# Producing the rounded high half of each projection weight block on the scalar engine instead of by a casting DMA

A Trainium2 kernel in raw Bass, reviewed for correctness before it was run.

## The reference

~~~python
import math
import jax, jax.numpy as jnp
from jax import lax
import numpy as np
D_MODEL = 1024
BATCH = 1
SEQ = 512
DEPTH = 1
DEC_BATCH = 8
DEC_SEQ = 1
PAST_LEN = 4096
PAGE_SIZE = 128
PLE_DIM = 256
A_WIDTH = D_MODEL
A_GROUPS = 8
A_GROUP_DIM = A_WIDTH // A_GROUPS
A_CHUNK = 128
GLA_HEADS = 4
GLA_DK = D_MODEL // 2 // GLA_HEADS
GLA_DV = D_MODEL // GLA_HEADS
GLA_RANK = 16
GLA_TAU = 16.0
GLA_CHUNK = 16
PEER_HEADS = 8
PEER_NKEYS = 128
PEER_N = PEER_NKEYS * PEER_NKEYS
PEER_DKEY = 256
PEER_TOPK = 16
PEER_BLOCK = 128
DEEPNORM_ALPHA = (2.0 * DEPTH) ** 0.25
DEEPNORM_BETA = (8.0 * DEPTH) ** -0.25
LN_EPS = 1e-5
IN_SIZES = (A_WIDTH, A_WIDTH, GLA_HEADS * GLA_DK, GLA_HEADS * GLA_DK, GLA_HEADS * GLA_DV, GLA_HEADS * GLA_DV, GLA_RANK, D_MODEL, D_MODEL)
IN_COLS = sum(IN_SIZES)
kernel_name = 'hybrid_gmlp_gla_peer_decoder_step'
def _layernorm(x, g, b):
    xf = x.astype(jnp.float32)
    mu = jnp.mean(xf, axis=-1, keepdims=True)
    var = jnp.mean(jnp.square(xf - mu), axis=-1, keepdims=True)
    return ((xf - mu) * lax.rsqrt(var + LN_EPS) * g + b).astype(x.dtype)
def _chunk_spatial_gate(u, v, w_s, b_s):
    bsz, L, _ = v.shape
    c = min(L, A_CHUNK)
    n = L // c
    mask = jnp.tril(jnp.ones((c, c), dtype=bool))
    w = jnp.where(mask, w_s[:, :c, :c], 0)
    vc = v.reshape(bsz, n, c, A_GROUPS, A_GROUP_DIM)
    z = jnp.einsum('gts,bnsgd->bntgd', w, vc) + b_s[:, :c].T[:, :, None]
    return u * z.reshape(bsz, L, A_WIDTH)
def _gla_chunk(S, qkvg):
    q, k, v, g = qkvg
    c = q.shape[1]
    b = jnp.cumsum(g, axis=1)
    o_inter = jnp.einsum('bthk,bhkv->bthv', q * jnp.exp(b), S)
    mask = jnp.tril(jnp.ones((c, c), dtype=bool))[None, :, :, None, None]
    diff = b[:, :, None] - b[:, None, :]
    decay = jnp.where(mask, jnp.exp(jnp.minimum(diff, 0.0)), 0.0)
    att = jnp.einsum('bthk,bshk,btshk->bhts', q, k, decay)
    o = o_inter + jnp.einsum('bhts,bshv->bthv', att, v)
    b_last = b[:, -1]
    S_new = jnp.exp(b_last)[..., None] * S + jnp.einsum('bshk,bshv->bhkv', k * jnp.exp(b_last[:, None] - b), v)
    return S_new, o
def _gla(q, k, v, g, S0):
    bsz, L = q.shape[:2]
    c = math.gcd(L, GLA_CHUNK)
    n = L // c
    def to_chunks(t):
        return jnp.moveaxis(t.reshape(bsz, n, c, *t.shape[2:]), 1, 0)
    S_fin, o = lax.scan(_gla_chunk, S0, (to_chunks(q), to_chunks(k), to_chunks(v), to_chunks(g)))
    o = jnp.moveaxis(o, 0, 1).reshape(bsz, L, GLA_HEADS, GLA_DV)
    return o, S_fin
def _peer(x, w_q, keys, u_tab, v_tab):
    bsz, L, d = x.shape
    T = bsz * L
    blk = math.gcd(T, PEER_BLOCK)
    half = PEER_DKEY // 2
    keys_f = keys.astype(jnp.float32)
    def block(xb):
        q = (xb @ w_q).reshape(blk, PEER_HEADS, 2, half).astype(jnp.float32)
        mu = jnp.mean(q, axis=-1, keepdims=True)
        q = (q - mu) * lax.rsqrt(jnp.mean(jnp.square(q - mu), axis=-1, keepdims=True) + LN_EPS)
        s = jnp.einsum('thpd,hpnd->thpn', q, keys_f)
        s1, i1 = lax.top_k(s[:, :, 0], PEER_TOPK)
        s2, i2 = lax.top_k(s[:, :, 1], PEER_TOPK)
        cand = (s1[..., :, None] + s2[..., None, :]).reshape(blk, PEER_HEADS, PEER_TOPK * PEER_TOPK)
        sc, ci = lax.top_k(cand, PEER_TOPK)
        e1 = jnp.take_along_axis(i1, ci // PEER_TOPK, axis=-1)
        e2 = jnp.take_along_axis(i2, ci % PEER_TOPK, axis=-1)
        idx = e1 * PEER_NKEYS + e2
        gate = jax.nn.softmax(sc, axis=-1)
        h = jax.nn.gelu(jnp.einsum('thkd,td->thk', u_tab[idx], xb).astype(jnp.float32))
        w = (gate * h).astype(xb.dtype)
        return jnp.einsum('thk,thkd->td', w, v_tab[idx])
    y = lax.map(block, x.reshape(T // blk, blk, d))
    return y.reshape(bsz, L, d)
def _layer(x, p, S0, w_in, w_s, b_s, ln_v_g, ln_v_b, w_gk, b_gk, gla_norm_g, w_br_a, w_br_b, w_o,
           ln1_g, ln1_b, peer_wq, peer_keys, peer_u, peer_v, ln2_g, ln2_b, w_pe, w_pg):
    bsz, L, _ = x.shape
    proj = x @ w_in
    splits = np.cumsum(IN_SIZES)[:-1].tolist()
    ua, va, q, k, v, r, gk_low, g_a, g_b = jnp.split(proj, splits, axis=-1)
    va_n = _layernorm(jax.nn.gelu(va), ln_v_g, ln_v_b)
    y_a = _chunk_spatial_gate(jax.nn.gelu(ua), va_n, w_s, b_s)
    qf = q.reshape(bsz, L, GLA_HEADS, GLA_DK).astype(jnp.float32) * (GLA_DK ** -0.5)
    kf = k.reshape(bsz, L, GLA_HEADS, GLA_DK).astype(jnp.float32)
    vf = v.reshape(bsz, L, GLA_HEADS, GLA_DV).astype(jnp.float32)
    log_a = jax.nn.log_sigmoid((gk_low @ w_gk + b_gk).astype(jnp.float32)).reshape(bsz, L, GLA_HEADS, GLA_DK) / GLA_TAU
    o, S_new = _gla(qf, kf, vf, log_a, S0.astype(jnp.float32))
    o = o * lax.rsqrt(jnp.mean(jnp.square(o), axis=-1, keepdims=True) + LN_EPS) * gla_norm_g.astype(jnp.float32)
    y_b = jax.nn.silu(r) * o.reshape(bsz, L, GLA_HEADS * GLA_DV).astype(x.dtype)
    m = jax.nn.sigmoid(g_a) * (y_a @ w_br_a) + jax.nn.sigmoid(g_b) * (y_b @ w_br_b)
    x1 = _layernorm(DEEPNORM_ALPHA * x + m @ w_o, ln1_g, ln1_b)
    x2 = _layernorm(DEEPNORM_ALPHA * x1 + _peer(x1, peer_wq, peer_keys, peer_u, peer_v), ln2_g, ln2_b)
    x3 = x2 + (p @ w_pe) * jax.nn.sigmoid(x2 @ w_pg)
    c = min(L, A_CHUNK)
    return x3, S_new, va_n[:, L - c:]
def setup_inputs(seed: int = 0) -> dict:
    key = jax.random.key(seed)
    ks = jax.random.split(key, 32)
    def nrm(k, shape, scale):
        return jax.random.normal(k, shape, jnp.float32) * scale
    return {
        'x_prompt': nrm(ks[0], (BATCH, SEQ, D_MODEL), 1.0),
        'x_sample': nrm(ks[1], (DEC_BATCH, DEC_SEQ, D_MODEL), 1.0),
        'state_gla': nrm(ks[2], (DEPTH, DEC_BATCH, GLA_HEADS, GLA_DK, GLA_DV), 0.5),
        'p_prompt': nrm(ks[3], (DEPTH, BATCH, SEQ, PLE_DIM), 1.0),
        'p_sample': nrm(ks[4], (DEPTH, DEC_BATCH, DEC_SEQ, PLE_DIM), 1.0),
        'w_in': nrm(ks[5], (DEPTH, D_MODEL, IN_COLS), D_MODEL ** -0.5),
        'w_s': nrm(ks[6], (DEPTH, A_GROUPS, A_CHUNK, A_CHUNK), A_CHUNK ** -0.5),
        'b_s': 1.0 + nrm(ks[7], (DEPTH, A_GROUPS, A_CHUNK), 0.1),
        'ln_v_g': 1.0 + nrm(ks[8], (DEPTH, A_WIDTH), 0.05),
        'ln_v_b': nrm(ks[9], (DEPTH, A_WIDTH), 0.02),
        'w_gk': nrm(ks[10], (DEPTH, GLA_RANK, GLA_HEADS * GLA_DK), GLA_RANK ** -0.5),
        'b_gk': nrm(ks[11], (DEPTH, GLA_HEADS * GLA_DK), 0.1),
        'gla_norm_g': 1.0 + nrm(ks[12], (DEPTH, GLA_DV), 0.05),
        'w_br_a': nrm(ks[13], (DEPTH, A_WIDTH, D_MODEL), A_WIDTH ** -0.5),
        'w_br_b': nrm(ks[14], (DEPTH, GLA_HEADS * GLA_DV, D_MODEL), (GLA_HEADS * GLA_DV) ** -0.5),
        'w_o': nrm(ks[15], (DEPTH, D_MODEL, D_MODEL), DEEPNORM_BETA * D_MODEL ** -0.5),
        'ln1_g': 1.0 + nrm(ks[16], (DEPTH, D_MODEL), 0.05),
        'ln1_b': nrm(ks[17], (DEPTH, D_MODEL), 0.02),
        'peer_wq': nrm(ks[18], (DEPTH, D_MODEL, PEER_HEADS * PEER_DKEY), D_MODEL ** -0.5),
        'peer_keys': nrm(ks[19], (DEPTH, PEER_HEADS, 2, PEER_NKEYS, PEER_DKEY // 2), (PEER_DKEY // 2) ** -0.5),
        'peer_u': nrm(ks[20], (DEPTH, PEER_N, D_MODEL), D_MODEL ** -0.5),
        'peer_v': nrm(ks[21], (DEPTH, PEER_N, D_MODEL), DEEPNORM_BETA),
        'ln2_g': 1.0 + nrm(ks[22], (DEPTH, D_MODEL), 0.05),
        'ln2_b': nrm(ks[23], (DEPTH, D_MODEL), 0.02),
        'w_pe': nrm(ks[24], (DEPTH, PLE_DIM, D_MODEL), PLE_DIM ** -0.5),
        'w_pg': nrm(ks[25], (DEPTH, D_MODEL, D_MODEL), D_MODEL ** -0.5),
    }
def reference(x_prompt, x_sample, state_gla, p_prompt, p_sample, w_in, w_s, b_s, ln_v_g, ln_v_b, w_gk, b_gk,
              gla_norm_g, w_br_a, w_br_b, w_o, ln1_g, ln1_b, peer_wq, peer_keys, peer_u, peer_v, ln2_g, ln2_b,
              w_pe, w_pg):
    yp, ys = x_prompt, x_sample
    gla_p, gla_s, cv_p, cv_s = [], [], [], []
    for i in range(DEPTH):
        params = (w_in[i], w_s[i], b_s[i], ln_v_g[i], ln_v_b[i], w_gk[i], b_gk[i], gla_norm_g[i], w_br_a[i],
                  w_br_b[i], w_o[i], ln1_g[i], ln1_b[i], peer_wq[i], peer_keys[i], peer_u[i], peer_v[i],
                  ln2_g[i], ln2_b[i], w_pe[i], w_pg[i])
        s0_prompt = jnp.zeros((x_prompt.shape[0], GLA_HEADS, GLA_DK, GLA_DV), jnp.float32)
        yp, sp, vp = _layer(yp, p_prompt[i], s0_prompt, *params)
        ys, ss, vs = _layer(ys, p_sample[i], state_gla[i], *params)
        gla_p.append(sp)
        gla_s.append(ss)
        cv_p.append(vp)
        cv_s.append(vs)
    return (yp, ys, jnp.stack(gla_p), jnp.stack(gla_s), jnp.stack(cv_p), jnp.stack(cv_s))
_drawn_inputs = setup_inputs
def setup_inputs(seed=0):
    import zlib
    import numpy as np
    out = dict(_drawn_inputs(seed))
    spreads = {}
    factors = {'ln_v_b': 2.857, 'ln2_b': 3.224}
    for name, (base, spread) in spreads.items():
        noise = np.random.default_rng([zlib.crc32(name.encode()), seed]).standard_normal(out[name].shape)
        drawn = base * np.exp(spread * noise) if base else spread * noise
        out[name] = __import__('jax').numpy.asarray(drawn.astype(out[name].dtype))
    for name, factor in factors.items():
        out[name] = (out[name] * factor).astype(out[name].dtype)
    return out
~~~

## The kernel before

This version passed the check below.

Parts that the change does not touch are left out, as marked.

~~~python
import math
from contextlib import ExitStack
import concourse.bass as bass
from concourse import mybir
F32 = mybir.dt.float32
F32R = mybir.dt.float32r
U32 = mybir.dt.uint32
ALU = mybir.AluOpType
ACT = mybir.ActivationFunctionType
AX = mybir.AxisListType
D = 1024
T, S = 512, 8
N = T + S
NT = T // 128
HALF = N // 2
KC = D // 128
G = 8
H, DK, DV, RANK = 4, 128, 256, 16
PH, NK, TOPK = 8, 128, 16
SLOTS = PH * TOPK
EPS = 1e-5
ALPHA = 2.0 ** 0.25
TAU = 16.0
NEG = -3.0e38
BC = 256
BLOCKS = [f"{name}{i}" for name, width in (("q", H * DK), ("k", H * DK), ("v", D), ("va", D), ("ua", D), ("r", D),
                                           ("ga", D), ("gb", D), ("bra", D), ("brb", D)) for i in range(width // BC)]
RING = 3
ROUTE_PARTS = 7
LEAD = 2
AHEAD = 4
UB, VB, DB = 5, 5, 6
ITERS = NT * PH
WO_AT = {1: -1, NT: 1, 2: 3, 3: 6}
FIRST_SAMPLE = 5
SAMPLE_DOTS_AT, SAMPLE_SUMS_AT = ITERS - 4, ITERS - 3
# ... lines 37 to 40 left out
def jobs():
    out = [(None, "low", 0)]
    for i, b in enumerate(BLOCKS):
        if b[:-1] in ("v", "va"):
            out += [(i, "natural", j) for j in range(NT + 1)]
        else:
            out += [(i, "columns", c) for c in range(BC // 128)]
        if b == "q1":
            out += [(None, "decay", h) for h in range(H)]
    return out
JOBS = jobs()
def done_with(name):
    return max(n for n, (b, _, _) in enumerate(JOBS) if b == BLOCKS.index(name)) + 1
BEFORE_GATES = done_with("r3")
BEFORE_BRANCH = done_with("gb3")
EARLY_GATES = done_with("ga2")
def decoder_step(nc, x_all, x_t, state, p_t, w_blk, w_gkl, w_gk, b_gk, ws_t, ws0, b_s, lnv_g, lnv_b, gn_g,
                 w_o, ln1_g, ln1_b, w_q, keys_t, u_tab, v_tab, ln2_g, ln2_b, w_pe, w_pg,
                 y_all, st_p, st_s, cv_p, cv_s):
    with ExitStack() as ctx:
        def sem(name):
            return ctx.enter_context(nc.semaphore(name))
        def tensor(name, shape, dt=F32):
            return ctx.enter_context(nc.sbuf_tensor(name, shape, dt))
        WORDS = 52224
# ... lines 66 to 69 left out
        def at(off, *shape, dtype=F32):
            n = math.prod(shape)
            assert off + n <= WORDS, (off, n)
            placed.append(off)
            t = nc.alloc_sbuf_tensor_at(f"at{off}_{len(placed)}", [128, *shape], dtype, offset=base + 4 * off)
            return t[(slice(None),) * (1 + len(shape))]
        BW, TW = 2 * KC * BC, KC * N
        O_ACT = RING * BW
        O_V = O_ACT + 4 * TW
        O_TMP = O_V + 2 * (NT + 1) * D
        w_hi, w_lo = ([at(BW * i + p * KC * BC, KC, BC, dtype=F32R) for i in range(RING)] for p in range(2))
        w_raw = [at(BW * i + KC * BC, KC, BC) for i in range(RING)]
        uaT, qkT, rT = (at(O_ACT + TW * i, KC, N) for i in range(1, 4))
        x_hi = at(O_ACT, KC, N, dtype=F32R)
# ... lines 84 to 141 left out
        abf = vals
        inds, abu = (tensor(n, [128, 2, TOPK], U32) for n in ("inds", "abu"))
        indf = tensor("indf", [128, 2, TOPK])
        top, ex, iota16 = (tensor(n, [128, TOPK]) for n in ("top", "ex", "iota16"))
        topi = tensor("topi", [128, TOPK], U32)
        iotau = tensor("iotau", [128, TOPK], U32)
        hraw, hact = (tensor(n, [128, 2, TOPK]) for n in ("hraw", "hact"))
        wgt = tensor("wgt", [128, 3, TOPK])
        bn, mv = tensor("bn", [128, 2, 6]), tensor("mv", [128, 2, 2])
        sd, rstd = tensor("sd", [128, 4]), tensor("rstd", [128, 4])
        soft = tensor("soft", [128, 3])
        ss = tensor("ss", [128, H])
        bgk, gng = tensor("bgk", [128, H]), tensor("gng", [128, 2])
        mid = tensor("mid", [128, NT, 2, H])
        fac = tensor("fac", [128, NT, H])
        egT = tensor("egT", [128, H, S])
        w00 = tensor("w00", [S, G])
        idxT = tensor("idxT", [SLOTS, S], U32)
        gateT, hS, aS = (tensor(n, [SLOTS, S]) for n in ("gateT", "hS", "aS"))
        wpad = tensor("wpad", [SLOTS, S, S])
        PJ = ctx.enter_context(nc.psum_tensor("PJ", [128, 2, 2, 512], F32))
        X = [ctx.enter_context(nc.psum_tensor(f"X{i}", [128, 1024], F32)) for i in range(2)]
        Y = PJ[:, 0, :, :]
        W = PJ[:, 1, :, :]
        sample_x1 = [X[0][:, :].rearrange("p (a b) -> p a b", a=2), W]
        RQ, RT = X[1][:, 0:512], X[1][:, 512:1024]
        small_in, row_in, gl_hi_ok, gl_raw_in, gl_ok, x_ok, x2_raw_in, x2_lo_ok = (sem(n) for n in (
            "small_in", "row_in", "gl_hi_ok", "gl_raw_in", "gl_ok", "x_ok", "x2_raw_in", "x2_lo_ok"))
        x_raw_in = [sem(f"x_raw_in{i}") for i in range(KC // 2)]
        x_hi_ok = sem("x_hi_ok")
        w_hi_in = [sem(f"w_hi_in{i}") for i in range(RING)]
        split_ok, ya_hi_ok, ya_lo_ok, yb_hi_ok, yb_lo_ok = (sem(n) for n in (
            "split_ok", "ya_hi_ok", "ya_lo_ok", "yb_hi_ok", "yb_lo_ok"))
        blk_in = [sem(f"blk_in{i}") for i in range(RING)]
        const_ok, cst_v = sem("const_ok"), sem("cst_v")
        pj_done, pj_act, pj_dve = sem("pj_done"), sem("pj_act"), sem("pj_dve")
        act_chain, dve_chain, pool_chain = sem("act_chain"), sem("dve_chain"), sem("pool_chain")
        soft_part, log_ok, mid_ok, e_ok, qk_ok = (sem(n) for n in ("soft_part", "log_ok", "mid_ok", "e_ok", "qk_ok"))
        var_ok, sd_ok, vn_ok = sem("var_ok"), sem("sd_ok"), sem("vn_ok")
        z_done, ya_ok = sem("z_done"), sem("ya_ok")
        att_done, att_ok, knat_ok, o_done, kv_done, s_ok = (sem(n) for n in (
            "att_done", "att_ok", "knat_ok", "o_done", "kv_done", "s_ok"))
        ss_ok, orms_ok, on_ok, ot_done, yb_ok = (sem(n) for n in ("ss_ok", "orms_ok", "on_ok", "ot_done", "yb_ok"))
        s0_in = [sem("s0_in0"), sem("s0_in1")]
        kpad_ok, outer_done, s0_new, os_done = (sem(n) for n in ("kpad_ok", "outer_done", "s0_new", "os_done"))
        cv_out, stp_out = sem("cv_out"), sem("stp_out")
        s0_out = [sem("s0_out0"), sem("s0_out1")]
        wo_in, ln1_in, keys_in, wpg_in, wpe_in, ln2_in = (sem(n) for n in (
            "wo_in", "ln1_in", "keys_in", "wpg_in", "wpe_in", "ln2_in"))
        xr_in = [sem(f"xr_in{j}") for j in range(NT + 1)]
        wq_in = [sem(f"wq_in{i}") for i in range(4)]
        pt_in = sem("pt_in")
        w_done, x1_ok, tr_done, x1t_ok = (sem(n) for n in ("w_done", "x1_ok", "tr_done", "x1t_ok"))
        q_done, rq_read, qn_ok, qt_done, qt_ok, s_done, route_ok, exp_in, exp_ok = (sem(n) for n in (
            "q_done", "rq_read", "qn_ok", "qt_done", "qt_ok", "s_done", "route_ok", "exp_in", "exp_ok"))
        u_in = [sem(f"u_in{i}") for i in range(UB)]
        v_in = [sem(f"v_in{i}") for i in range(VB)]
        u_used, h_ok, w_ok, diag_ok, v_used, y_done = (sem(n) for n in (
            "u_used", "h_ok", "w_ok", "diag_ok", "v_used", "y_done"))
        y_read, x2_ok, x2t_ok, g_done, g_ok, pe_done, x3_ok = (sem(n) for n in (
            "y_read", "x2_ok", "x2t_ok", "g_done", "g_ok", "pe_done", "x3_ok"))
# ... lines 203 to 210 left out
        def step(n):
            j, h = head_at(max(n, 0))
            ahead = head_at(n + LEAD) if n + LEAD < ITERS else None
            following = head_at(n + LEAD + 1) if n + LEAD + 1 < ITERS else None
            samples = (NT, (n - FIRST_SAMPLE) // 3) if n in range(FIRST_SAMPLE, FIRST_SAMPLE + 3 * PH, 3) else None
            out = []
            at_k = {"dots": 0, "sums": 0}
# ... lines 218 to 231 left out
            wide = [("wo", tile) for tile, at_step in WO_AT.items() if at_step == n]
            if h == 2 and j:
                wide = [("pg", j - 1)]
            if n == ITERS - 2:
                wide = [("pg", NT)]
            for w in wide:
                for part in range(4):
                    parts.insert(min(len(parts), 4 + 3 * part), (*w, part))
            parts = [("x1", tile, part) for tile, at_step in WO_AT.items() if at_step == n - 1
                     for part in range(4)] + parts
            if h == 3 and j:
                parts.append(("pe", j - 1, 3))
            if n == ITERS - 1:
                parts.append(("pe", NT, 3))
            if h == 1 and j:
                parts.insert(1, ("turn", "x2", j - 1))
            if n == FIRST_SAMPLE - 1:
                parts.insert(4, ("turn", "x1", NT))
            if h == 5 and j + 1 < NT:
                parts.insert(4, ("turn", "x1", j + 1))
            if n == ITERS - 2:
# ... lines 253 to 255 left out
            if n == SAMPLE_DOTS_AT:
                out += [("sample dot", b) for b in range(S)]
            if h == 0 and j:
                upto("dots", 1)
                for part in range(4):
# ... lines 261 to 266 left out
            d0, s0 = at_k["dots"], at_k["sums"]
            for i, part in enumerate(parts):
                out.append(part)
                f = (i + 1) / (len(parts) + 1)
                upto("sums", s0 + int((TOPK - s0) * f))
                upto("dots", min(TOPK, d0 + int((TOPK - d0) * f) + 1))
# ... lines 273 to 277 left out
        PLAN = whole("wo", 0) + whole("x1", 0) + [("turn", "x1", 0), ("q", 0, 0)]
# ... lines 279 to 282 left out
        def numbers(keys):
            return {k: n for n, k in enumerate(keys)}
        WIDE = numbers(e[:2] for e in PLAN if e[0] in ("wo", "pg", "pe") and e[2] == 3)
        TURN = numbers(e[1:] for e in PLAN if e[0] == "turn")
        ROUTE = numbers(e[1:3] for e in PLAN if e[0] == "q")
        X1 = numbers(e[1] for e in PLAN if e[0] == "x1" and e[2] == 0)
        X2 = numbers(e[1] for e in PLAN if e[0] == "x2" and e[2] == 0)
        SD = numbers([("va", j) for j in range(NT + 1)] + [("o", j) for j in range(NT + 1)]
                     + [e[:2] if e[0] != "route" else e[:3] for e in PLAN
                        if (e[0] in ("x1", "x2") and e[2] == 0) or (e[0] == "route" and e[3] == 0)])
        READ = numbers(e[:2] for e in PLAN if e[0] in ("x1", "x2") and e[2] == 0)
        LAST_X1 = list(X1)[-1]
# ... lines 295 to 298 left out
        U_SAMPLE, V_SAMPLE = (SAMPLE_DOTS_AT + 1) * TOPK, SAMPLE_SUMS_AT * TOPK
        @block.sync
        def _(sp):
# ... lines 302 to 305 left out
            def load_block(i):
                if i >= RING:
                    sp.wait_ge(pj_done, done_with(BLOCKS[i - RING]))
                sp.dma_start(w_raw[i % RING], w_blk[i]).then_inc(blk_in[i % RING], 16)
            load_block(0)
            sp.dma_start(wgk, w_gk).then_inc(small_in, 16)
            sp.dma_start(bgk[:, :], b_gk).then_inc(small_in, 16)
            for i in range(1, RING):
                load_block(i)
            sp.dma_start(wsT, ws_t).then_inc(row_in, 16)
# ... lines 316 to 318 left out
            sp.dma_start(gng[:, :], gn_g).then_inc(row_in, 16)
            for i in range(RING, BLOCKS.index("ga0") + RING):
                load_block(i)
                if i == RING + BLOCKS.index("k0"):
                    sp.dma_start(bsrow, b_s).then_inc(row_in, 16)
            sp.dma_start(S0[0], state[0]).then_inc(s0_in[0], 16)
# ... lines 325 to 334 left out
            for h in range(H):
# ... lines 336 to 338 left out
                if h + 2 < H:
                    sp.wait_ge(s0_out[h % 2], 16)
                    sp.dma_start(S0[h % 2], state[h + 2]).then_inc(s0_in[h % 2], 16)
            for i in range(BLOCKS.index("ga0") + RING, len(BLOCKS)):
                load_block(i)
            sp.wait_ge(yb_ok, NT + 1)
# ... lines 345 to 347 left out
            sp.dma_start(ln1g, ln1_g.partition_broadcast(128)).then_inc(ln1_in, 16)
            sp.wait_ge(pj_done, done_with("bra3"))
            for i in range(2):
                sp.dma_start(w_wide[i], w_o[i]).then_inc(wo_in, 16)
            for i in range(2):
                sp.wait_ge(pj_done, done_with(BLOCKS[len(BLOCKS) - RING + i]))
                sp.dma_start(wq[i], w_q[i]).then_inc(wq_in[i], 16)
            sp.wait_ge(pj_dve, len(JOBS) - BEFORE_BRANCH)
            sp.dma_start(ln1b, ln1_b.partition_broadcast(128)).then_inc(ln1_in, 16)
            for j in range(NT + 1):
                sp.dma_start(x1[0:rows(j), j, :], x_all[cols(j), :]).then_inc(xr_in[j], 16)
            sp.dma_start(keysT, keys_t).then_inc(keys_in, 16)
            for i in range(2, 4):
                sp.dma_start(wq[i], w_q[i]).then_inc(wq_in[i], 16)
            sp.wait_ge(w_done, WIDE["wo", LAST_X1] + 1)
            sp.dma_start(ln2g, ln2_g.partition_broadcast(128)).then_inc(ln2_in, 16)
            sp.dma_start(ln2b, ln2_b.partition_broadcast(128)).then_inc(ln2_in, 16)
            for i in range(2):
                sp.dma_start(w_wide[i], w_pg[i]).then_inc(wpg_in, 16)
            sp.dma_start(wpe, w_pe).then_inc(wpe_in, 16)
            order = list(X2)
            for i, j in enumerate(order):
                if i:
                    sp.wait_ge(w_done, WIDE["pe", order[i - 1]] + 1)
                sp.dma_start(pT[:, :, 0:rows(j)], p_t[:, :, cols(j)]).then_inc(pt_in, 16)
                sp.wait_ge(x3_ok, i + 1)
                sp.dma_start(y_all[cols(j), :], x1[0:rows(j), j, :]).then_inc(y_out, 16)
            sp.wait_ge(cv_out, 32)
            sp.wait_ge(y_out, 16 * (NT + 1))
        @block.gpsimd
        def _(pool):
            def load_high(i):
                if i >= RING:
                    pool.wait_ge(pj_done, done_with(BLOCKS[i - RING]))
                pool.dma_start(w_hi[i % RING], w_blk[i]).then_inc(w_hi_in[i % RING], 16)
            def low_part(i):
                pool.wait_ge(blk_in[i % RING], 16 * (i // RING + 1))
                pool.wait_ge(w_hi_in[i % RING], 16 * (i // RING + 1))
                pool.tensor_tensor(w_lo[i % RING], w_raw[i % RING], w_hi[i % RING], ALU.subtract).then_inc(split_ok, 1)
            load_high(0)
            low_part(0)
            for i in range(1, RING):
                load_high(i)
            pool.memset(ident[:, :], 0.0).then_inc(pool_chain, 1)
            pool.memset(mask, 1.0).then_inc(pool_chain, 1)
            pool.memset(ones, 1.0).then_inc(const_ok, 1)
            pool.memset(qpad, 0.0).then_inc(const_ok, 1)
            pool.memset(wpad[:, :, :], 0.0).then_inc(const_ok, 1)
            pool.iota(iotau[:, :], pattern=[[1, TOPK]], base=0, channel_multiplier=0).then_inc(pool_chain, 1)
            pool.wait_ge(pool_chain, 3)
            pool.tensor_copy(iota16[:, :], iotau[:, :]).then_inc(const_ok, 1)
            pool.affine_select(out=ident[:, :], in_=ident[:, :], compare_op=ALU.not_equal, fill=1.0, base=0,
                               pattern=[[-1, 128]], channel_multiplier=1).then_inc(const_ok, 1)
            pool.affine_select(out=mask, in_=mask, compare_op=ALU.is_ge, fill=0.0, base=0,
                               pattern=[[1, 128]], channel_multiplier=-1).then_inc(const_ok, 1)
            for i in range(1, RING):
                low_part(i)
            for i in range(RING, len(BLOCKS)):
                load_high(i)
                low_part(i)
                if i == BLOCKS.index("ga2"):
                    pool.wait_ge(x2_raw_in, 16)
                    pool.wait_ge(x_ok, KC // 2)
                    for p in range(2):
                        c = slice(p * KC // 2, (p + 1) * KC // 2)
                        pool.tensor_tensor(x_lo[1][:, c, :], x_raw[1][:, c, :], x_hi[:, c, :], ALU.subtract).then_inc(
                            x2_lo_ok, 1)
            def gather_u(m, rows_of):
                if m >= UB:
                    pool.wait_ge(u_used, m - UB + 1)
                pool.indirect_dma_start(ubuf[m % UB], None, u_tab, bass.IndirectOffsetOnAxis(rows_of, 0)).then_inc(
                    u_in[m % UB], 16)
            def gather_v(m, rows_of):
                if m >= VB:
                    pool.wait_ge(v_used, m - VB + 1)
                pool.indirect_dma_start(vbuf[m % VB], None, v_tab, bass.IndirectOffsetOnAxis(rows_of, 0)).then_inc(
                    v_in[m % VB], 16)
            pool.wait_ge(route_ok, 1)
            for k in range(TOPK):
                gather_u(u_number(0, k), idx[:, 0, k:k + 1])
            for n in range(ITERS):
                if n + 1 < ITERS:
                    pool.wait_ge(route_ok, ROUTE[(n + 1) // PH, (n + 1) % PH] + 1)
                if n == SAMPLE_DOTS_AT:
                    pool.wait_ge(it_ok, 2)
                    for b in range(S):
                        gather_u(U_SAMPLE + b, idxT[:, b:b + 1])
                if n == SAMPLE_SUMS_AT:
                    for b in range(S):
# ... lines 437 to 442 left out
        def _(act):
# ... lines 444 to 452 left out
            dest = {"q": (qkT, 0), "k": (qkT, 4), "ua": (uaT, 0), "r": (rT, 0), "ga": (gaT, 0), "gb": (gbT, 0)}
            func = {"q": ACT.Copy, "k": ACT.Copy, "ua": ACT.Gelu_apprx_tanh, "r": ACT.Silu,
                    "ga": ACT.Sigmoid, "gb": ACT.Sigmoid, "v": ACT.Copy, "va": ACT.Gelu_apprx_tanh}
            def evacuate(n):
                blk, kind, part = JOBS[n]
                act.wait_ge(pj_done, n + 1)
                half = PJ[:, n % 2, :, 0:HALF]
                if kind == "low":
                    act.activation(gkl.rearrange("p (a b) -> p a b", a=2), half[0:RANK], ACT.Copy).then_inc(pj_act, 1)
                elif kind == "decay":
                    act.activation(logT[:, part, :].rearrange("p (a b) -> p a b", a=2), half, ACT.Identity,
                                   bias=bgk[:, part:part + 1]).then_inc(pj_act, 1)
                elif kind == "columns":
                    name = BLOCKS[blk]
                    t, c0 = dest[name[:-1]]
                    c = c0 + BC // 128 * int(name[-1]) + part
                    act.activation(t[:, c, :].rearrange("p (a b) -> p a b", a=2), half, func[name[:-1]],
                                   scale=DK ** -0.5 if name[:-1] == "q" else 1.0).then_inc(pj_act, 1)
                else:
                    name = BLOCKS[blk]
                    t = vN if name[:-1] == "v" else vaN
                    c = BC * int(name[-1])
                    p = rows(part)
                    act.activation(t[0:p, part, c:c + BC], PJ[0:p, n % 2, 0, 0:BC], func[name[:-1]]).then_inc(pj_act, 1)
            def soft_logs():
                act.wait_ge(pj_act, n_log)
                tmp = rT[:, 0:H, :]
                link(act.activation(tmp, logT, ACT.Abs))
                link(act.activation(tmp, tmp, ACT.Exp, scale=-1.0))
                act.activation(tmp, tmp, ACT.Ln, bias=1.0).then_inc(soft_part, 1)
            def decays(j):
                if j < NT:
                    act.wait_ge(mid_ok, j + 1)
                    if j:
                        act.wait_ge(qk_ok, j)
                    for h in range(H):
                        act.activation(Ep[:, h, :], logT[:, h, cols(j)], ACT.Exp, scale=1.0 / TAU,
                                       bias=mid[:, j, 0, h:h + 1])
                        last = act.activation(Em[:, h, :], logT[:, h, cols(j)], ACT.Exp, scale=-1.0 / TAU,
                                              bias=mid[:, j, 1, h:h + 1])
                    last.then_inc(e_ok, 1)
                    return
                act.wait_ge(mid_ok, NT + 1)
                link(act.activation(fac[:, :, :], fac[:, :, :], ACT.Exp, scale=1.0 / TAU))
                act.activation(egT[:, :, :], logT[:, :, T:N], ACT.Exp, scale=1.0 / TAU).then_inc(e_ok, 1)
            n_log = max(n for n, (_, kind, _) in enumerate(JOBS) if kind == "decay") + 1
            n_va = done_with("va3")
            act.wait_ge(gl_raw_in, 16)
            act.activation(gl_hi, gl_raw, ACT.Copy).then_inc(gl_hi_ok, 1)
            for i in range(KC // 2):
                c = slice(2 * i, 2 * i + 2)
                act.wait_ge(x_raw_in[i], 16)
                act.activation(x_hi[:, c, :], x_raw[0][:, c, :], ACT.Copy).then_inc(x_hi_ok, 1)
            for n in range(n_log):
                evacuate(n)
            soft_logs()
            for n in range(n_log, BEFORE_GATES):
                evacuate(n)
                for j in range(NT + 1):
                    if n == done_with("v1") + 3 * j - 1:
                        decays(j)
                    if n == n_va + (3 * j + 1) // 2:
                        deviation(("va", j), rows(j), 1, mv[0:rows(j), 0, 1:2])
            def gla_norm(j):
                p = rows(j)
                act.wait_ge(o_done, j + 1)
                if j:
                    act.wait_ge(ot_done, j)
                for h in range(H):
                    last = act.activation(oN[0:p, h, :], X[1][0:p, h * DV:(h + 1) * DV], ACT.Square,
                                          accum_out=ss[0:p, h:h + 1])
                last.then_inc(ss_ok, 1)
                deviation(("o", j), p, H, rstd[0:p, 0:H])
                act.wait_ge(orms_ok, j + 1)
                for h in range(H):
                    last = act.activation(oN[0:p, h, :], X[1][0:p, h * DV:(h + 1) * DV], ACT.Copy,
                                          scale=rstd[0:p, h:h + 1])
                last.then_inc(on_ok, 1)
            act.wait_ge(qk_ok, NT)
            for j in range(NT):
                act.wait_ge(att_done, j + 1)
                act.activation(knat, X[0][:, 512:1024].rearrange("p (a b) -> p a b", a=H), ACT.Copy).then_inc(knat_ok, 1)
                gla_norm(j)
            act.wait_ge(att_done, NT + 1)
            act.wait_ge(kv_done, NT)
            act.activation(knat[0:S], X[0][0:S, 0:512].rearrange("p (a b) -> p a b", a=H), ACT.Copy).then_inc(knat_ok, 1)
            for n in range(BEFORE_GATES, EARLY_GATES):
                evacuate(n)
            gla_norm(NT)
            act.wait_ge(cv_out, 32)
            for n in range(EARLY_GATES, BEFORE_BRANCH):
                evacuate(n)
                if n == EARLY_GATES + 1:
                    act.wait_ge(yb_ok, NT + 1)
                    act.activation(ya_hi, uaT, ACT.Copy).then_inc(ya_hi_ok, 1)
            act.activation(yb_hi, rT, ACT.Copy).then_inc(yb_hi_ok, 1)
            def route(j, h, part):
                p, r = rows(j), ROUTE[j, h]
                if part == 1:
                    deviation(("route", j, h), p, 2, mv[0:p, :, 1:2].rearrange("p a b -> p (a b)"))
                elif part == 2:
                    act.wait_ge(qt_done, r + 1)
                    act.activation(qT[:, :, 0:p], RT[:, 0:256].rearrange("p (a b) -> p a b", a=2)[:, :, 0:p],
                                   ACT.Copy).then_inc(qt_ok, 1)
                elif part == 5:
                    act.wait_ge(exp_in, r + 1)
                    act.activation(ex[0:p, :], top[0:p, :], ACT.Exp, bias=soft[0:p, 0:1],
                                   accum_out=soft[0:p, 1:2]).then_inc(exp_ok, 1)
            def diagonals(n, ks):
                for k in ks:
                    m = n * TOPK + k
                    if k == 0:
                        act.wait_ge(w_ok, n + 1)
                    if m >= DB:
                        act.wait_ge(v_used, v_number(*divmod(m - DB, TOPK)) + 1)
                    act.activation(diag[m % DB], ident[:, :], ACT.Copy, scale=wgt[:, n % 3, k:k + 1]).then_inc(diag_ok, 1)
            for e in PLAN:
                what, args = e[0], e[1:]
                if what in ("x1", "x2"):
                    if args[1] == 0:
                        deviation(e[:2], rows(args[0]), 1, mv[0:rows(args[0]), 0, 1:2])
                elif what == "turn":
                    name, j = args
                    p = rows(j)
                    act.wait_ge(tr_done, TURN[args] + 1)
                    dst = x1Ts if args == ("x1", NT) else (x1T if name == "x1" else x2T)[:, :, 0:p]
                    act.activation(dst, X[0][:, :].rearrange("p (a b) -> p a b", a=KC)[:, :, 0:p], ACT.Copy).then_inc(
                        x1t_ok, 1)
                elif what == "route":
# ... lines 582 to 584 left out
                elif what == "weights":
                    n = args[0]
                    act.wait_ge(h_ok, n + 1)
                    act.activation(hact[:, n % 2, :], hraw[:, n % 2, :], ACT.Gelu_apprx_tanh).then_inc(g_ok, 1)
                elif what == "pg" and args[1] == 3:
                    j = args[0]
                    p = rows(j)
# ... lines 592 to 595 left out
                elif what == "samples":
                    act.wait_ge(it_done, 2)
                    act.activation(gateT[:, :], X[0][:, 512:512 + S], ACT.Copy).then_inc(it_ok, 1)
                elif what == "sample dot" and args[0] == S - 1:
                    act.wait_ge(hs_ok, 1)
                    act.activation(aS[:, :], hS[:, :], ACT.Gelu_apprx_tanh).then_inc(gs_ok, 1)
        @block.vector
        def _(v):
# ... lines 604 to 608 left out
            def row_stats(src, p):
                v.bn_stats(bn[0:p, 0, :], src[:, 0:512])
                link(v.bn_stats(bn[0:p, 1, :], src[:, 512:1024]))
                link(v.bn_aggr(mv[0:p, 0, :], bn[0:p].rearrange("p a b -> p (a b)")))
                v.tensor_scalar(mv[0:p, 0, 1:2], mv[0:p, 0, 1:2], EPS, None, ALU.add).then_inc(var_ok, 1)
            def inverse(key, p, n):
                v.wait_ge(sd_ok, SD[key] + 1)
# ... lines 616 to 640 left out
            for j in range(NT):
                m = logT[:, :, 128 * j + 63:128 * j + 64].rearrange("p a b -> p (a b)")
                link(v.tensor_scalar(mid[:, j, 0, :], m, -1.0 / TAU, None, ALU.mult))
                v.tensor_scalar(mid[:, j, 1, :], m, 1.0 / TAU, None, ALU.mult).then_inc(mid_ok, 1)
            for j in range(NT):
                m = logT[:, :, 128 * j + 63:128 * j + 64].rearrange("p a b -> p (a b)")
# ... lines 647 to 652 left out
            ins.then_inc(mid_ok, 1)
            v.wait_ge(pj_act, done_with("k1"))
            for j in range(NT):
                v.wait_ge(e_ok, j + 1)
# ... lines 657 to 664 left out
            for j in range(NT + 1):
                n = [i for i, (b, _, part) in enumerate(JOBS)
                     if b is not None and BLOCKS[b] == "va3" and part == j][0]
                v.wait_ge(pj_act, n + 1)
                layernorm(vaN[0:rows(j), j, :], ("va", j), lnvg, lnvb, vn_ok)
            def gate_values(j):
                v.wait_ge(z_done, j + 1)
                if j == 0:
                    v.wait_ge(pj_act, done_with("ua3"))
                p = rows(j)
                z = X[j % 2][:, 0:G * p].rearrange("p (a b) -> p a b", a=G)
# ... lines 676 to 696 left out
            for j in range(NT):
# ... lines 698 to 710 left out
                for h in range(H):
                    last = v.tensor_scalar(Sst[:, h, :], src[:, h, :], fac[:, j, h:h + 1], None, ALU.mult)
                    chain[0] += 1
                    last.then_inc(dve_chain, 1)
# ... lines 715 to 740 left out
            v.tensor_tensor(ya_lo, uaT, ya_hi, ALU.subtract).then_inc(ya_lo_ok, 1)
            v.wait_ge(pj_act, BEFORE_BRANCH)
            for n in range(BEFORE_BRANCH, len(JOBS)):
                blk, _, part = JOBS[n]
                name = BLOCKS[blk]
                c = BC // 128 * int(name[-1]) + part
                ga, gb = (t[:, c, :].rearrange("p (a b) -> p a b", a=2) for t in (gaT, gbT))
                v.wait_ge(pj_done, n + 1)
                half = PJ[:, n % 2, :, 0:HALF]
                if name[:-1] == "bra":
                    v.tensor_tensor(ga, ga, half, ALU.mult).then_inc(pj_dve, 1)
                    if n == BEFORE_BRANCH:
                        v.wait_ge(yb_hi_ok, 1)
                    v.tensor_tensor(yb_lo[:, c, :], rT[:, c, :], yb_hi[:, c, :], ALU.subtract).then_inc(yb_lo_ok, 1)
                else:
                    v.wait_ge(pj_dve, n - BEFORE_BRANCH)
                    link(v.tensor_tensor(gb, gb, half, ALU.mult))
                    v.tensor_tensor(ga, ga, gb, ALU.add).then_inc(pj_dve, 1)
# ... lines 759 to 772 left out
            def route(j, h, part):
                p, r = rows(j), ROUTE[j, h]
                if part == 0:
# ... lines 776 to 779 left out
                    link(v.bn_aggr(mv[0:p, 1, :], bn[0:p, 1, :]))
                    v.tensor_scalar(mv[0:p, :, 1:2], mv[0:p, :, 1:2], EPS, None, ALU.add).then_inc(var_ok, 1)
                elif part == 1:
                    link(inverse(("route", j, h), p, 2))
# ... lines 784 to 795 left out
                elif part == 4:
# ... lines 797 to 799 left out
                    top16(top[0:p], topi[0:p], cand[0:p])
                    link(v.tensor_scalar(soft[0:p, 0:1], top[0:p, 0:1], -1.0, None, ALU.mult))
                    v.sem_inc(exp_in, 1)
                elif part == 5:
                    v.tensor_scalar(abu[0:p, 0, :], topi[0:p], 4, None, ALU.logical_shift_right)
                    link(v.tensor_scalar(abu[0:p, 1, :], topi[0:p], 15, None, ALU.bitwise_and))
                    link(v.tensor_copy(abf[0:p], abu[0:p]))
                    link(v.tensor_tensor(onehot[0:p], abf[0:p].unsqueeze(3).broadcast_to([p, 2, TOPK, TOPK]),
# ... lines 808 to 812 left out
                else:
# ... lines 814 to 817 left out
                    gate_out, idx_out = (gates[:, m, :], idx[:, m, :]) if j < NT else (gatesS[:, s], idxf[:, s])
                    v.tensor_scalar(gate_out[0:p], ex[0:p, :], soft[0:p, 2:3], None, ALU.mult)
                    link(v.scalar_tensor_tensor(out=idx_out[0:p], in0=e12[0:p, 0, :], scalar=float(NK),
                                                in1=e12[0:p, 1, :], op0=ALU.mult, op1=ALU.add))
# ... lines 822 to 906 left out
        def _(pe):
            mm = nc.tensor.matmul
            def project(n):
                blk, kind, part = JOBS[n]
                if n >= 2:
                    if n - 2 < BEFORE_BRANCH:
                        pe.wait_ge(pj_act, n - 1)
                    else:
                        pe.wait_ge(pj_dve, n - 1 - BEFORE_BRANCH)
                out = PJ[:, n % 2, :, :]
                if kind == "decay":
                    pe.wait_ge(pj_act, 1)
                    pe.wait_ge(small_in, 32)
                    for s in range(2):
                        last = mm(out[:, s, 0:HALF], wgk[:, part * DK:(part + 1) * DK], gkl[:, s * HALF:(s + 1) * HALF],
                                  start=True, stop=True)
                    last.then_inc(pj_done, 1)
                    return
                if kind == "low":
                    pe.wait_ge(gl_ok, 1)
                    wh, wl = gl_hi, gl_lo
                else:
                    pe.wait_ge(split_ok, blk + 1)
                    wh, wl = w_hi[blk % RING], w_lo[blk % RING]
                name = BLOCKS[blk][:-1] if blk is not None else ""
                if name == "bra":
                    pe.wait_ge(ya_lo_ok, 1)
# ... lines 934 to 942 left out
                for c in range(KC):
                    if kind == "low" and c % 2 == 0:
                        pe.wait_ge(x_ok, 1 + c // 2)
                    for i, (w, x) in enumerate(((wh, xh), (wh, xl), (wl, xh))):
# ... lines 947 to 952 left out
                        for s in range(2):
                            last = mm(out[0:m.stop - m.start, s, 0:HALF], w[:, c, m], x[:, c, s * HALF:(s + 1) * HALF],
                                      start=start, stop=stop)
                last.then_inc(pj_done, 1)
            for n in range(BEFORE_GATES):
                project(n)
# ... lines 959 to 971 left out
            def turn_output(j):
# ... lines 973 to 977 left out
                if j == NT:
                    pe.wait_ge(pj_act, EARLY_GATES)
                for c in range(KC):
                    last = nc.tensor.transpose(PJ[:, j % 2, c // 4, (c % 4) * 128:(c % 4) * 128 + p],
# ... lines 982 to 1136 left out
            def sample_sums():
# ... lines 1138 to 1147 left out
                pe.sem_inc(ys_done, 1)
            pe.wait_ge(pj_dve, len(JOBS) - BEFORE_BRANCH)
            pe.wait_ge(wo_in, 32)
            for e in PLAN:
# ... lines 1152 to 1171 left out
def kernel(**inputs):
# ... lines 1173 to 1220 left out
    for name, t in ins.items():
        arrays[f"in_{name}"] = np.ascontiguousarray(t)
        aps.append(nc.dram_tensor(f"in_{name}", t.shape, F32, kind="ExternalInput").ap())
    for name, shape in outs.items():
        aps.append(nc.dram_tensor(f"out_{name}", shape, F32, kind="ExternalOutput").ap())
# ... lines 1226 to 1233 left out
~~~

## The change

Each projection weight block is split into a float32r high part and a residual low part. The earlier version read every block from DRAM twice, once raw and once through a casting DMA on the gpsimd queue. This version loads it once and lets the scalar engine round the raw copy into `w_hi`, signalling `w_hi_ok`, after which gpsimd forms the residual in place. The roundings are interleaved with the PSUM evacuations, two blocks ahead of the one being evacuated, and blocks that the sync queue loads only after the state traffic are handled separately.

~~~diff
--- before.py
+++ after.py
@@ -168,9 +168,9 @@
         small_in, row_in, gl_hi_ok, gl_raw_in, gl_ok, x_ok, x2_raw_in, x2_lo_ok = (sem(n) for n in (
             "small_in", "row_in", "gl_hi_ok", "gl_raw_in", "gl_ok", "x_ok", "x2_raw_in", "x2_lo_ok"))
         x_raw_in = [sem(f"x_raw_in{i}") for i in range(KC // 2)]
         x_hi_ok = sem("x_hi_ok")
-        w_hi_in = [sem(f"w_hi_in{i}") for i in range(RING)]
+        w_hi_ok = sem("w_hi_ok")
         split_ok, ya_hi_ok, ya_lo_ok, yb_hi_ok, yb_lo_ok = (sem(n) for n in (
             "split_ok", "ya_hi_ok", "ya_lo_ok", "yb_hi_ok", "yb_lo_ok"))
         blk_in = [sem(f"blk_in{i}") for i in range(RING)]
         const_ok, cst_v = sem("const_ok"), sem("cst_v")
@@ -375,20 +375,11 @@
             sp.wait_ge(cv_out, 32)
             sp.wait_ge(y_out, 16 * (NT + 1))
         @block.gpsimd
         def _(pool):
-            def load_high(i):
-                if i >= RING:
-                    pool.wait_ge(pj_done, done_with(BLOCKS[i - RING]))
-                pool.dma_start(w_hi[i % RING], w_blk[i]).then_inc(w_hi_in[i % RING], 16)
             def low_part(i):
-                pool.wait_ge(blk_in[i % RING], 16 * (i // RING + 1))
-                pool.wait_ge(w_hi_in[i % RING], 16 * (i // RING + 1))
+                pool.wait_ge(w_hi_ok, i + 1)
                 pool.tensor_tensor(w_lo[i % RING], w_raw[i % RING], w_hi[i % RING], ALU.subtract).then_inc(split_ok, 1)
-            load_high(0)
-            low_part(0)
-            for i in range(1, RING):
-                load_high(i)
             pool.memset(ident[:, :], 0.0).then_inc(pool_chain, 1)
             pool.memset(mask, 1.0).then_inc(pool_chain, 1)
             pool.memset(ones, 1.0).then_inc(const_ok, 1)
             pool.memset(qpad, 0.0).then_inc(const_ok, 1)
@@ -399,12 +390,9 @@
             pool.affine_select(out=ident[:, :], in_=ident[:, :], compare_op=ALU.not_equal, fill=1.0, base=0,
                                pattern=[[-1, 128]], channel_multiplier=1).then_inc(const_ok, 1)
             pool.affine_select(out=mask, in_=mask, compare_op=ALU.is_ge, fill=0.0, base=0,
                                pattern=[[1, 128]], channel_multiplier=-1).then_inc(const_ok, 1)
-            for i in range(1, RING):
-                low_part(i)
-            for i in range(RING, len(BLOCKS)):
-                load_high(i)
+            for i in range(len(BLOCKS)):
                 low_part(i)
                 if i == BLOCKS.index("ga2"):
                     pool.wait_ge(x2_raw_in, 16)
                     pool.wait_ge(x_ok, KC // 2)
@@ -496,19 +484,32 @@
                 link(act.activation(fac[:, :, :], fac[:, :, :], ACT.Exp, scale=1.0 / TAU))
                 act.activation(egT[:, :, :], logT[:, :, T:N], ACT.Exp, scale=1.0 / TAU).then_inc(e_ok, 1)
             n_log = max(n for n, (_, kind, _) in enumerate(JOBS) if kind == "decay") + 1
             n_va = done_with("va3")
+            def high_part(i):
+                act.wait_ge(blk_in[i % RING], 16 * (i // RING + 1))
+                if i >= RING:
+                    act.wait_ge(pj_done, done_with(BLOCKS[i - RING]))
+                act.activation(w_hi[i % RING], w_raw[i % RING], ACT.Copy).then_inc(w_hi_ok, 1)
+            first_job = {n: b for n, (b, _, part) in enumerate(JOBS) if b is not None and part == 0}
+            late = BLOCKS.index("ga0") + RING
+            def evacuate_and_round(n):
+                evacuate(n)
+                if n in first_job and first_job[n] + RING - 1 < late:
+                    high_part(first_job[n] + RING - 1)
             act.wait_ge(gl_raw_in, 16)
             act.activation(gl_hi, gl_raw, ACT.Copy).then_inc(gl_hi_ok, 1)
             for i in range(KC // 2):
                 c = slice(2 * i, 2 * i + 2)
                 act.wait_ge(x_raw_in[i], 16)
                 act.activation(x_hi[:, c, :], x_raw[0][:, c, :], ACT.Copy).then_inc(x_hi_ok, 1)
+            for i in range(RING - 1):
+                high_part(i)
             for n in range(n_log):
-                evacuate(n)
+                evacuate_and_round(n)
             soft_logs()
             for n in range(n_log, BEFORE_GATES):
-                evacuate(n)
+                evacuate_and_round(n)
                 for j in range(NT + 1):
                     if n == done_with("v1") + 3 * j - 1:
                         decays(j)
                     if n == n_va + (3 * j + 1) // 2:
@@ -536,17 +537,23 @@
             act.wait_ge(att_done, NT + 1)
             act.wait_ge(kv_done, NT)
             act.activation(knat[0:S], X[0][0:S, 0:512].rearrange("p (a b) -> p a b", a=H), ACT.Copy).then_inc(knat_ok, 1)
             for n in range(BEFORE_GATES, EARLY_GATES):
-                evacuate(n)
+                evacuate_and_round(n)
             gla_norm(NT)
             act.wait_ge(cv_out, 32)
+            for i in range(late, first_job[EARLY_GATES] + RING - 1):
+                high_part(i)
             for n in range(EARLY_GATES, BEFORE_BRANCH):
                 evacuate(n)
+                if n in first_job:
+                    high_part(first_job[n] + RING - 1)
                 if n == EARLY_GATES + 1:
                     act.wait_ge(yb_ok, NT + 1)
                     act.activation(ya_hi, uaT, ACT.Copy).then_inc(ya_hi_ok, 1)
             act.activation(yb_hi, rT, ACT.Copy).then_inc(yb_hi_ok, 1)
+            for i in range(first_job[BEFORE_BRANCH] + RING - 1, len(BLOCKS)):
+                high_part(i)
             def route(j, h, part):
                 p, r = rows(j), ROUTE[j, h]
                 if part == 1:
                     deviation(("route", j, h), p, 2, mv[0:p, :, 1:2].rearrange("p a b -> p (a b)"))
~~~

## The check

The check is the build for the chip, then a run in the instruction-level simulator with its race detector on. The run must end, and the outputs must be finite and agree with the reference within bounds. The ways it can end:

A. it passes
B. a data race: two accesses to the same memory (SBUF, PSUM or DRAM) that nothing orders, a PSUM bank conflict among them
C. a semaphore race: a wait that different increments can meet, or an increment or clear that is not ordered with a wait and can change what the wait sees
D. deadlock or hang: instructions wait on each other for ever, whether the build finds the cycle, the simulator stops, or the run times out
E. NaN or inf turns up in an output or on the way
F. wrong values: finite, but they differ from the reference by more than the check allows
G. a read of memory that was never written or still holds another tile's data, or an access out of bounds
H. the build refuses the kernel: no space, an operand or instruction that the hardware rules do not allow, or a check of the builder such as low-precision accumulation
I. the chip stops the program with an error

## The review, before the run

**Numbering.** There are 36 blocks: q 0-1, k 2-3, v 4-7, va 8-11, ua 12-15, r 16-19, ga 20-23, gb 24-27, bra 28-31, brb 32-35. There are 101 jobs. r3 ends at 68, so `BEFORE_GATES` = 69. ga0 is 69-70, `EARLY_GATES` = 75, `BEFORE_BRANCH` = 85, and `late` = 23.

**Coverage of `high_part`.**
- The prologue issues 0-1, and jobs 0-68 issue 2-21.
- Job 69 issues 22. Jobs 71 and 73 are held back by `< late`.
- The catch-up loop issues 23-24, and jobs 75, 77, 79, 81 and 83 issue 25-29.
- The tail issues 30-35.
- Each block is rounded once and in order, so `w_hi_ok` reaches 36 and `pool.wait_ge(w_hi_ok, i + 1)` names the right block. The lookups `first_job[75]` and `first_job[85]` exist.

**Ring buffers.**
- `w_raw` and `w_lo` share bytes. ACT reads `w_raw` before it increments `w_hi_ok`, and Pool overwrites those bytes only after that. Safe.
- The next DMA into the slot waits for `pj_done`, which follows PE, `split_ok`, Pool, `w_hi_ok` and ACT. Safe.
- Overwriting `w_hi` waits for `done_with(BLOCKS[i - RING])`, which covers both PE and Pool readers. Safe.
- Pool no longer waits on `blk_in`, but ACT did before signalling. Safe by transitivity.

**Semaphores.** `blk_in[i % RING]` cannot reach its next multiple of 16 before ACT has passed the earlier wait, because the next load needs `pj_done` of that block. Safe.

**Numerics and operands.** An ACT copy from float32 to float32r is already used for `x_hi` and `gl_hi`. The residual is taken against what was actually stored. Safe.

**Progress at the start and the end.**
- `high_part(b + 2)` follows evacuation of the first job of block b, so its `pj_done` wait is already met. The sync queue's load has the same condition.
- The tail roundings 30-35 come after `yb_hi_ok`, so DVE and PE can continue. Blocks 23 and up come after the sync queue's state loop, whose ACT inputs are already issued. Safe.

**The doubtful place: block 22, around job 69.** Pool has a second duty here. After `low_part(22)`, under `if i == BLOCKS.index("ga2")`, it forms `x_lo[1]` and increments `x2_lo_ok`.

Before the change, reaching that code needed only r3 complete (`pj_done` 69) and two loads. Now `low_part(22)` needs `w_hi_ok` ≥ 23. ACT has issued only blocks 0-21, so the count is 22. The 23rd increment comes after `evacuate(69)`, which waits for `pj_done` ≥ 70, meaning PE has finished the first ga0 job.

The question is which copy of x that job reads. The operand choice in `project` is not shown, but three things point to the second copy:
- The reload of x is needed only if `x_lo[0]` is overwritten, and the recurrence scratch is the likely occupant. `S0[0]` is loaded directly after `load_block(22)`, whose wait is "r3 done".
- The old position of the Pool step is the last one that works if ga0 is the first user. The following `load_high(23)` needed ga0 finished.
- The constant that divides the jobs is named `BEFORE_GATES`.

If ga0 waits on `x2_lo_ok`, the cycle closes. PE's job 69 waits for Pool's `x2_lo_ok`. Pool waits for `w_hi_ok` 23. ACT waits in `evacuate(69)` for `pj_done` 70. No other engine can supply any of these. It would be harmless only if `x_lo[1]` is first read at ga3 (job 75), because then job 69 runs and releases `high_part(22)`.

The cure would be to round block 22 before `evacuate(69)`, since its load needs only r3. Alternatively, the `x_lo[1]` step could move ahead of `low_part(22)`.

**Least trust:** `evacuate_and_round(69)` against the Pool step at ga2.

A 31%, B 4%, C 2%, D 57%, E 1%, F 2%, G 1%, H 1%, I 1%.

Forecast: D.

## The result

The version deadlocked.

~~~text
DeadlockException: Deadlock detected!
simulate(): machine quiescent with 43 timeline(s) still parked — deadlock:
  core 0 I-13625: parked on DeviceAcquire { device: Engine { engine: PE, component: WAIT_STAGE }, role: OTHER, parts: DeviceParts { mask: 65535, mode: 0 } }
  core 0 I-13625: parked on SemWait { wait: SyncWait { sync_type: semaphore, id: 107, ant_name: Some("x2_lo_ok"), wait_mode: sem_ge_imm, wait_value: Some(2), wait_reg: None }, receive_overhead_ns: 29 }
  core 0 I-13626: parked on DeviceAcquire { device: Engine { engine: PE, component: WAIT_STAGE }, role: OTHER, parts: DeviceParts { mask: 65535, mode: 0 } }
  core 0 I-13627: parked on DeviceAcquire { device: Engine { engine: PE, component: WAIT_STAGE }, role: OTHER, parts: DeviceParts { mask: 65535, mode: 0 } }
  core 0 I-13628: parked on DeviceAcquire { device: Engine { engine: PE, component: WAIT_STAGE }, role: OTHER, parts: DeviceParts { mask: 65535, mode: 0 } }
  core 0 I-13629: parked on DeviceAcquire { device: Engine { engine: PE, component: WAIT_STAGE }, role: OTHER, parts: DeviceParts { mask: 65535, mode: 0 } }
  core 0 I-13630: parked on DeviceAcquire { device: Engine { engine: PE, component: WAIT_STAGE }, role: OTHER, parts: DeviceParts { mask: 65535, mode: 0 } }
  core 0 I-13631: parked on DeviceAcquire { device: Engine { engine: PE, component: WAIT_STAGE }, role: OTHER, parts: DeviceParts { mask: 65535, mode: 0 } }
  core 0 I-13632: parked on DeviceAcquire { device: Engine { engine: PE, component: WAIT_STAGE }, role: OTHER, parts: DeviceParts { mask: 65535, mode: 0 } }
  core 0 I-13642
~~~

## The repair

A later version passed the same check. Against the failing version:

~~~diff
--- before.py
+++ after.py
@@ -387,19 +387,19 @@
             pool.iota(iotau[:, :], pattern=[[1, TOPK]], base=0, channel_multiplier=0).then_inc(pool_chain, 1)
             pool.wait_ge(pool_chain, 3)
             pool.tensor_copy(iota16[:, :], iotau[:, :]).then_inc(const_ok, 1)
             pool.affine_select(out=ident[:, :], in_=ident[:, :], compare_op=ALU.not_equal, fill=1.0, base=0,
                                pattern=[[-1, 128]], channel_multiplier=1).then_inc(const_ok, 1)
             pool.affine_select(out=mask, in_=mask, compare_op=ALU.is_ge, fill=0.0, base=0,
                                pattern=[[1, 128]], channel_multiplier=-1).then_inc(const_ok, 1)
             for i in range(len(BLOCKS)):
                 low_part(i)
-                if i == BLOCKS.index("ga2"):
+                if i == BLOCKS.index("ga1"):
                     pool.wait_ge(x2_raw_in, 16)
                     pool.wait_ge(x_ok, KC // 2)
                     for p in range(2):
                         c = slice(p * KC // 2, (p + 1) * KC // 2)
                         pool.tensor_tensor(x_lo[1][:, c, :], x_raw[1][:, c, :], x_hi[:, c, :], ALU.subtract).then_inc(
                             x2_lo_ok, 1)
             def gather_u(m, rows_of):
                 if m >= UB:
                     pool.wait_ge(u_used, m - UB + 1)
~~~

## Why

**The fault.** The change makes the 23rd increment of `w_hi_ok` depend on the first gate job. On Pool, the step that this job needs sits behind that same increment.

**The numbers.** There are 36 blocks and 101 jobs. r3 ends with job 68, and ga0 is block 20 with jobs 69 and 70. ga2 is block 22.

`evacuate_and_round(n)` rounds block b + 2 after the evacuation of block b's first job. The prologue and jobs 0 to 68 therefore issue `high_part` for blocks 0 to 21, which leaves `w_hi_ok` at 22. Block 22 is rounded by `evacuate_and_round(69)`.

**The three engines, in code order:**
- **ACT.** `evacuate(69)` comes first, with `act.wait_ge(pj_done, n + 1)`, which is `pj_done` ≥ 70. `high_part(22)` follows and would give increment 23 of `w_hi_ok`.
- **Pool.** `low_part(22)` comes first, with `pool.wait_ge(w_hi_ok, i + 1)`, which is 23. The branch `if i == BLOCKS.index("ga2"):` follows. Its loop over two halves gives both increments of `x2_lo_ok`.
- **PE.** The wait `x2_lo_ok` ≥ 2 comes before the last matmul of job 69, which would raise `pj_done` to 70.

Each first step waits for another engine's second step. PE waits for Pool, Pool waits for ACT, and ACT waits for PE.

The message shows the PE link directly: PE is parked on `x2_lo_ok` with `wait_value: Some(2)`. The PE rows after it are queued at the same engine's wait stage.

**Why PE had not completed job 69.** The PE line that waits on `x2_lo_ok` is left out, so this is an inference. Had job 69 finished, `pj_done` would be 70 and the wait in `evacuate(69)` would be met. `high_part(22)` needs only `pj_done` 69 and block 22's load, which the sync queue issues on the same condition. Pool would then get its 23.

**Why it worked before.** Pool fetched `w_hi` itself. `load_high(22)` waited for `pj_done` 69, the end of r3, and no gate job was involved.

**The repair.** One line moves the step from after `low_part(22)` to after `low_part(21)`, by testing for "ga1". On Pool, the only thing taken out of the path to `x2_lo_ok` is `low_part(22)`, with its wait for `w_hi_ok` 23. The waits on `x2_raw_in` and `x_ok` are unchanged. Since the repaired version passes, the 23rd rounding was what held the step back.

`low_part(21)` needs `w_hi_ok` 22. That increment comes from `high_part(21)`, issued after job 67, the first job of r3, so no gate job is needed. Job 69 can then run, ACT rounds block 22, and Pool goes on to `low_part(22)`.

This cures the cycle and does not silence the check. The waits of PE and ACT stay as they were. The repair contains no other line.

**Not settled.** The printed message breaks off after PE rows, so the ACT and Pool rows of the 43 parked timelines are not seen. Their places follow from code order. ACT may be parked at `evacuate(69)` or at an earlier wait. In either case `high_part(22)` lies behind `evacuate(69)`.

## On a chip

It would hang on a chip too: the three waits are semaphore waits in the engines' own instruction streams, and every instruction printed here that would raise those counts further lies behind one of these waits. This rests on the code's order and on the Trainium skill, "Debugging Trainium Hangs", which names unsatisfiable semaphore waits as a cause of kernel hangs; no chip run is shown.

## The review in hindsight

The review was right in the letter and the cause. The deciding step was to compare counts at block 22: "ACT has issued only blocks 0-21, so the count is 22. The 23rd increment comes after `evacuate(69)`". It looked at Pool's second duty at `ga2` instead of stopping at the matching total of 36 increments and 36 waits.

The PE link had to be inferred, because the operand choice in `project` is left out. The review found evidence in the old placement: the step stood just before `load_high(23)`, which waited for ga0. It also named a harmless alternative, a first use at ga3, but its "only" was too narrow: a first use in any job after 69 would not close this cycle. The deadlock speaks against all of these, since job 69 would then have released `high_part(22)`.

Its second suggested cure, moving the `x_lo[1]` step ahead of `low_part(22)`, is the repair that passed.

## What to carry to other kernels

When a producer moves to another engine, list everything else the old engine does behind the waits that now depend on the new one. Equal totals of increments and waits do not show progress: count which increment each wait needs, and which earlier wait on the producing engine stands before it. A side duty placed at a fixed trip of a loop inherits that trip's waits, so recheck its position whenever those waits change.
